# A change to a kernel

A Trainium2 kernel in Tile for eight cores. Each change is traced through the code before it is run; then its result is given, and at the end why.

## The inputs

From the reference program:

~~~python
D_MODEL = 1024
BATCH = 1
SEQ = 512
DEPTH = 1
ROPE_THETA = 10000.0
NORM_EPS = 1e-6
GN_EPS = 1e-5
RET_HEADS = 4
RET_DK = 64
RET_DV = 128
RET_CHUNK = 128
NSA_HEADS = 8
NSA_KV_HEADS = 2
NSA_DK = 64
NSA_GROUP = NSA_HEADS // NSA_KV_HEADS
CMP_BLOCK = 32
CMP_STRIDE = 16
CMP_HID = 256
SLC_BLOCK = 64
SLC_TOPK = 16
SLC_LOCAL = 2
WINDOW = 512
NSA_QBLOCK = 128
SEL_BIG = 1e9
NEG = -1e30
D_RET = RET_HEADS * RET_DV
D_NSA = NSA_HEADS * NSA_DK
D_MIX = D_RET + D_NSA
RET_QK = RET_HEADS * RET_DK
NSA_KV = NSA_KV_HEADS * NSA_DK
NSA_GATES = 3 * NSA_HEADS
SPLITS = [RET_QK, RET_QK, D_RET, D_RET, D_NSA] + [NSA_KV] * 6 + [NSA_GATES]
IN_COLS = sum(SPLITS)
D_FF = 2816
CONV_WIDTH = 3
kernel_name = 'hybrid_retention_nsa_convffn_sandwich'
_drawn_inputs = setup_float32
def setup_float32(seed: int = 0) -> dict:
    key = jax.random.key(0)
    ks = jax.random.split(key, 20)
    L = DEPTH
    def nrm(k, shape, scale):
        return jax.random.normal(k, shape, jnp.float32) * scale
    def gain(k, shape):
        return 1.0 + 0.02 * jax.random.normal(k, shape, jnp.float32)
    return {
        'x': nrm(ks[0], (BATCH, SEQ, D_MODEL), 1.0),
        'norm_mix_pre': gain(ks[1], (L, D_MODEL)),
        'w_in': nrm(ks[2], (L, D_MODEL, IN_COLS), D_MODEL ** -0.5),
        'ret_gn_w': gain(ks[3], (L, D_RET)),
        'cmp_k_pos': nrm(ks[4], (L, CMP_BLOCK, NSA_DK), 0.02),
        'cmp_k_w1': nrm(ks[5], (L, CMP_BLOCK * NSA_DK, CMP_HID), (CMP_BLOCK * NSA_DK) ** -0.5),
        'cmp_k_w2': nrm(ks[6], (L, CMP_HID, NSA_DK), CMP_HID ** -0.5),
        'cmp_v_pos': nrm(ks[7], (L, CMP_BLOCK, NSA_DK), 0.02),
        'cmp_v_w1': nrm(ks[8], (L, CMP_BLOCK * NSA_DK, CMP_HID), (CMP_BLOCK * NSA_DK) ** -0.5),
        'cmp_v_w2': nrm(ks[9], (L, CMP_HID, NSA_DK), CMP_HID ** -0.5),
        'w_out': nrm(ks[10], (L, D_MIX, D_MODEL), D_MIX ** -0.5),
        'norm_mix_post': gain(ks[11], (L, D_MODEL)),
        'norm_ffn_pre': gain(ks[12], (L, D_MODEL)),
        'ffn_w_up': nrm(ks[13], (L, D_MODEL, 2 * D_FF), D_MODEL ** -0.5),
        'ffn_conv': nrm(ks[14], (L, CONV_WIDTH, 2 * D_FF), CONV_WIDTH ** -0.5),
        'ffn_w_down': nrm(ks[15], (L, D_FF, D_MODEL), D_FF ** -0.5),
        'norm_ffn_post': gain(ks[16], (L, D_MODEL)),
    }
def setup_float32(seed=0):
    import zlib
    import numpy as np
    out = dict(_drawn_inputs(seed))
    spreads = {}
    factors = {'ret_gn_w': 3.929,
     'cmp_k_pos': 64.0,
     'cmp_v_pos': 6.579,
     'norm_mix_post': 3.439,
     'norm_ffn_pre': 3.483,
     'norm_ffn_post': 17.482}
    for name, (base, spread) in spreads.items():
        noise = np.random.default_rng([zlib.crc32(name.encode()), seed]).standard_normal(out[name].shape)
        drawn = base * np.exp(spread * noise) if base else spread * noise
        out[name] = __import__('jax').numpy.asarray(drawn.astype(out[name].dtype))
    for name, factor in factors.items():
        out[name] = (out[name] * factor).astype(out[name].dtype)
    return out
def setup_inputs():
    return {k: jnp.asarray(v).astype(jnp.bfloat16) for k, v in setup_float32(0).items()}
~~~

## The kernel

This version passes the check below.

~~~python
from contextlib import ExitStack
import numpy as np
import ml_dtypes
import concourse.bass as bass
from concourse import mybir
from concourse.libnrt import PhysicalAddress, get_dma_mask_from_physical, logical_to_physical_core_id
BF = mybir.dt.bfloat16
F32 = mybir.dt.float32
AF = mybir.ActivationFunctionType
ALU = mybir.AluOpType
AX = mybir.AxisListType
ET = mybir.EngineType
GROUPS = [list(range(8))]
EPS = 1e-6
GN_EPS = 1e-5
NEG = -1e30
def input_shard_spec():
    r4 = ("core_b", "hbm")
    r8 = ("core_a", "core_b", "hbm")
    return {
        "cmp_k_w1": (None, r4, None),
        "cmp_v_w1": (None, r4, None),
        "cmp_k_pos": (None, r4, None),
        "cmp_v_pos": (None, r4, None),
        "ret_gn_w": (None, r8),
    }
def _bf(a):
    return np.ascontiguousarray(np.asarray(a, dtype=np.float32).astype(ml_dtypes.bfloat16))
def _tables():
    inv = 1.0 / (10000.0 ** (np.arange(0, 64, 2, dtype=np.float64) / 64))
    p = np.arange(128)
    t = np.arange(512)
    ang = inv[p % 32][:, None] * t[None, :]
    cs = np.stack([np.cos(ang), np.sin(ang)], 1)
    ret = np.zeros((4, 128, 2, 512))
    for h in range(4):
        lg = np.log(1.0 - 2.0 ** (-5.0 - h))
        f = np.exp(lg * (t - 256.0))
        ret[h, :64] = cs[:64] * f
        ret[h, 64:] = cs[64:] / f * 0.125
    rot = np.zeros((64, 64))
    for d in range(32):
        rot[d + 32, d] = -1.0
        rot[d, d + 32] = 1.0
    q = np.arange(128)
    c = {}
    m1 = np.where(q[None, :] <= q[:, None], 0.0, NEG)
    m01 = np.concatenate([m1, 0 * m1, m1], 1)
    tri = np.where(q[:, None] <= q[None, :], 1.0, 0.0)
    r2 = np.zeros((128, 128))
    r2[:64, :64] = rot
    r2[64:, 64:] = rot
    c["r2"] = r2
    idup = np.zeros((128, 128))
    idup[:64, :64] = np.eye(64)
    idup[:64, 64:] = np.eye(64)
    idup[64:] = idup[:64]
    c["idup"] = idup
    rdup = np.zeros((128, 128))
    rdup[:64, :64] = rot
    rdup[:64, 64:] = rot
    rdup[64:] = rdup[:64]
    c["rdup"] = rdup
    c["m01"] = m01
    c["tri"] = tri
    n = np.arange(32)
    ok = np.zeros((128, 4, 32))
    for i in range(4):
        ok[:, i, :] = ((16 * n + 31)[None, :] <= (128 * i + q)[:, None]) & (n < 31)[None, :]
    c["mc"] = np.where(ok > 0, 0.0, NEG).reshape(128, 128)
    c["ok"] = ok.reshape(128, 128)
    ce = 16 * n + 31
    ca = inv[p % 32][:, None] * ce[None, :]
    c["ccos"] = np.cos(ca)
    c["csin"] = np.sin(ca)
    names = list(c)
    offs, o = {}, 0
    for k in names:
        offs[k] = (o, c[k].shape[1])
        o += c[k].shape[1]
    return _bf(np.concatenate([c[k] for k in names], 1)), offs, _bf(cs.reshape(128, 1024)), _bf(ret.reshape(4, 128, 1024))
def kernel(tc, ins, outs):
    from concourse.masks import make_identity
    nc = tc.nc
    V, S, T, G = nc.vector, nc.scalar, nc.tensor, nc.gpsimd
    const_np, offs, cs_np, ret_np = _tables()
    const_d = nc.inline_tensor(const_np, name="tconst")
    cs_d = nc.inline_tensor(cs_np, name="tcs")
    ret_d = nc.inline_tensor(ret_np, name="tret")
    x = ins["x"][0]
    w_in = ins["w_in"][0].rearrange("(k p) c -> p k c", p=128)
    w_out = ins["w_out"][0]
    w_up = ins["ffn_w_up"][0].rearrange("(k p) c -> p k c", p=128)
    w_dn = ins["ffn_w_down"][0]
    out = outs[0][0]
    with (
        tc.sbuf_pool(name="sb", bufs=1) as sb,
        tc.sbuf_pool(name="wk", bufs=2) as wk,
        tc.tile_pool(name="ps", bufs=1, space=bass.MemoryType.PSUM) as ps,
        tc.manual_schedule(engines={ET.PE, ET.Activation, ET.DVE, ET.Pool, ET.SP}),
        ExitStack() as es,
    ):
        def mm(dt=F32, shape=(128, 512)):
            return ps.tile(list(shape), dt, name="mm", tag="mm", bufs=4)
        def tpb(shape=(128, 1024)):
            return ps.tile(list(shape), BF, name="tp", tag="tp", bufs=2)
        def ob(shape=(128, 512)):
            return ps.tile(list(shape), F32, name="ob", tag="ob", bufs=2)
        hall = sb.tile([128, 8, 124], BF, name="hall")
        stall = sb.tile([128, 8, 24], F32, name="stall")
        rcvR = sb.tile([128, 8, 64], BF, name="rcvR")
        rcvN = sb.tile([128, 8, 64], BF, name="rcvN")
        h2x = [sb.tile([128, 8, 2, 64], BF, name=f"h2a{q}") for q in range(1, 4)]
        h2y = [sb.tile([128, 8, 64], BF, name=f"h2b{hf}") for hf in range(2)]
        rcvF = sb.tile([128, 3, 8, 64], BF, name="rcvF")
        cc = es.enter_context(tc.collective(
            replica_groups=GROUPS, sems=12,
            shared_outs=[hall[:], stall[:], rcvR[:], rcvN[:], *[h[:] for h in h2y + h2x], rcvF[:]],
        ))
        sems = list(cc.sems)
        def gather(dst, src):
            sem = sems.pop()
            cc.wait_inc(sem, cc.remote_dma_broadcast_einops(dst, src, remote_sem=sem, repeat="R p f -> S p R f"),
                        acquire=[dst])
        def a2a(snd, rcv):
            sem = sems.pop()
            cc.wait_inc(sem, cc.remote_dma_broadcast_einops(rcv, snd, remote_sem=sem, rearrange="R p S f -> S p R f"),
                        acquire=[rcv])
        x_sb = [sb.tile([128, 2, 1024], BF, name=f"x_sb{h}", tag=f"f{h}") for h in range(2)]
        for i in range(4):
            nc.sync.dma_start(out=x_sb[i // 2][:, i % 2], in_=x[128 * i:128 * (i + 1), :])
        nw = sb.tile([8, 128], BF, name="nw")
        S.dma_start(out=nw[:], in_=ins["norm_mix_pre"][0].rearrange("(k p) -> k p", p=128))
        posw = sb.tile([8, 128], BF, name="posw")
        S.dma_start(out=posw[:, 0:64], in_=ins["cmp_k_pos"][0])
        S.dma_start(out=posw[:, 64:128], in_=ins["cmp_v_pos"][0])
        dmy = sb.tile([128, 2], F32, name="dmy")
        epst = sb.tile([128, 1], F32, name="epst")
        V.memset(epst[:], EPS)
        S.activation(dmy[:, 0:1], epst[:], AF.Abs_reciprocal_sqrt)
        zt = sb.tile([128, 512], BF, name="zt")
        V.memset(zt[:], 0.0)
        pv = V.partition_id()
        gp = G.partition_id()
        n0 = V.snap((pv // 2) % 2)
        l0 = V.snap((pv % 2) * 8)
        s1 = V.snap(1 - n0)
        p1 = V.snap(pv % 2)
        r2_ = V.snap((pv // 2) * 2)
        lt = T.snap((T.partition_id() % 2) * 8)
        ga = G.snap((gp // 4) * 4)
        gb_ = G.snap((gp // 4) * 4 + 2)
        ident = sb.tile([128, 128], BF, name="ident")
        make_identity(nc, ident[:])
        gepst = sb.tile([128, 1], F32, name="gepst")
        V.memset(gepst[:], GN_EPS)
        one = sb.tile([128, 128], BF, name="one")
        V.memset(one[:], 1.0)
        cst = sb.tile([128, const_np.shape[1]], BF, name="cst")
        def C(nm, rows=128):
            o, n = offs[nm]
            return cst[0:rows, o:o + n]
        pid = nc.sync.partition_id()
        g = pid // 4
        b = (pid // 2) % 2
        p = pid % 2
        rh = pid // 2
        h0 = g * 4 + p * 2 + b
        h1 = g * 4 + p * 2 + 1 - b
        fc = nc.s_assert_within(pid * 384 - ((pid + 1) // 8) * 256, 0, 2432)
        wq = sb.tile([128, 8, 128], BF, name="wq")
        wkk = sb.tile([128, 8, 64], BF, name="wkk")
        wr = sb.tile([128, 8, 128], BF, name="wr")
        wc = sb.tile([128, 8, 128], BF, name="wc")
        wt = sb.tile([128, 8, 195], BF, name="wt")
        wg = sb.tile([128, 8, 24], BF, name="wg")
        def wload(dst, off, n=64):
            nc.sync.dma_start(out=dst, in_=w_in[:, :, bass.ds(off, n)])
        wload(wkk[:], b * 256 + g * 64 + 2304)
        wload(wq[:, :, 0:64], h0 * 64 + 1536)
        wload(wq[:, :, 64:128], h1 * 64 + 1536)
        cs = sb.tile([128, 2, 512], BF, name="cs")
        nc.sync.dma_start(out=cs[:], in_=cs_d[:, :].rearrange("p (a t) -> p a t", a=2))
        ncut = offs["tri"][0]
        nc.sync.dma_start(out=cst[:, 0:ncut], in_=const_d[:, 0:ncut])
        wload(wc[:, :, 0:64], g * 64 + 2048)
        wload(wc[:, :, 64:128], g * 64 + 2176)
        w1 = sb.tile([128, 8, 256], BF, name="w1")
        nc.sync.dma_start(out=w1[0:64], in_=ins["cmp_k_w1"][0].rearrange("(l d) h -> d l h", d=64))
        nc.sync.dma_start(out=w1[64:128], in_=ins["cmp_v_w1"][0].rearrange("(l d) h -> d l h", d=64))
        nc.sync.dma_start(out=cst[:, ncut:], in_=const_d[:, ncut:])
        rcs = sb.tile([128, 2, 512], BF, name="rcs")
        nc.sync.dma_start(
            out=rcs[:], in_=ret_d[bass.ds(rh, 1), :, :].rearrange("o p (a t) -> p (o a) t", a=2)
        )
        wload(wr[:, :, 0:64], rh * 64)
        wload(wr[:, :, 64:128], rh * 64 + 256)
        wload(wg[:], 2816, 24)
        wload(wt[:, :, 0:64], b * 256 + g * 64 + 2432)
        wload(wt[:, :, 64:128], pid * 64 + 512)
        wload(wt[:, :, 131:195], pid * 64 + 1024)
        w2 = sb.tile([128, 2, 2, 64], BF, name="w2")
        nc.sync.dma_start(out=w2[:, 0], in_=ins["cmp_k_w2"][0].rearrange("(m p) c -> p m c", p=128))
        nc.sync.dma_start(out=w2[:, 1], in_=ins["cmp_v_w2"][0].rearrange("(m p) c -> p m c", p=128))
        gn = sb.tile([128, 64], BF, name="gn")
        nc.sync.dma_start(out=gn[:], in_=ins["ret_gn_w"][0:1, :].to_broadcast([128, 64]))
        cw = sb.tile([3, 2, 384], BF, name="cw")
        xo = sb.tile([128, 512], BF, name="xo")
        wb = sb.tile([128, 2, 512], BF, name="wb")
        nf = sb.tile([8, 128], BF, name="nf")
        def late_loads():
            nc.sync.dma_start(
                out=cw[:],
                in_=ins["ffn_conv"][0].rearrange("w (s c) -> w s c", s=2)[:, :, bass.ds(fc, 384)],
            )
            nc.sync.dma_start(out=nf[:], in_=ins["norm_ffn_pre"][0].rearrange("(k p) -> k p", p=128))
            for hf in range(2):
                nc.sync.dma_start(out=xo[64 * hf:64 * hf + 64], in_=x[bass.ds(pid * 64, 64), 512 * hf:512 * hf + 512])
                wbv = wb[64 * hf:64 * hf + 64]
                if hf:
                    wuload(1, 0, None)
                for j, nm in enumerate(("norm_mix_post", "norm_ffn_post")):
                    nc.sync.dma_start(
                        out=wbv[:, j], in_=ins[nm][0:1, 512 * hf:512 * hf + 512].to_broadcast([64, 512]),
                    )
        def warm(n):
            wm = mm()
            for _ in range(n):
                T.matmul(wm[:], zt[:, 0:128], zt[:], start=True, stop=True)
        warm(3)
        nwp = mm(BF, (128, 1024))
        nwT = sb.tile([128, 8], F32, name="nwT")
        ss = sb.tile([128, 4], F32, name="ss")
        hT = sb.tile([128, 8, 512], BF, name="hT", tag="h8")
        def sumsq(i, e):
            junk = wk.tile([128, 1024], BF, name="junk", tag="cv0")
            if e is S:
                S.activation(junk[:], x_sb[i // 2][:, i % 2], AF.Square, accum_out=ss[:, i:i + 1])
            else:
                e.scalar_tensor_tensor(
                    out=junk[:], in0=x_sb[i // 2][:, i % 2], scalar=1.0, in1=x_sb[i // 2][:, i % 2],
                    op0=ALU.mult, op1=ALU.mult, accum_out=ss[:, i:i + 1],
                )
        sumsq(0, V)
        sumsq(1, S)
        y2 = sb.tile([128, 4, 2, 64], BF, name="y2")
        G.memset(y2[:], 0.0)
        rs = sb.tile([128, 4], F32, name="rs")
        dg = sb.tile([128, 4, 128], BF, name="dg")
        def rsdg(h):
            hs = slice(2 * h, 2 * h + 2)
            S.activation(rs[:, hs], ss[:, hs], AF.Abs_reciprocal_sqrt, bias=epst[:], scale=1.0 / 1024)
            G.tensor_tensor(out=dg[:, hs], in0=ident[:].unsqueeze(1).to_broadcast([128, 2, 128]),
                            in1=rs[:, hs].unsqueeze(2).to_broadcast([128, 2, 128]), op=ALU.mult)
        rsdg(0)
        sumsq(2, S)
        sumsq(3, S)
        rsdg(1)
        blk2 = sb.tile([128, 128], F32, name="blk2")
        for hf in range(2):
            r = slice(64 * hf, 64 * hf + 64)
            G.tensor_scalar(out=blk2[r].rearrange("p (a q) -> p a q", a=2),
                            in0=ident[r, r].unsqueeze(1).to_broadcast([64, 2, 64]), scalar1=1.0 / 1024, scalar2=None, op0=ALU.mult)
        for h in range(2):
            tps = [tpb(), tpb()] if h == 0 else [mm(BF, (128, 1024)) for _ in range(3)]
            tvs = [tp[:].rearrange("p (k t) -> p k t", k=4) for tp in tps]
            src = [tvs[2][:, k - 6] if h == 1 and k > 5 else tvs[k // 4][:, k % 4] for k in range(8)]
            for i in (2 * h, 2 * h + 1):
                for k in range(8):
                    T.transpose(src[k][:, 128 * (i - 2 * h):128 * (i - 2 * h + 1)],
                                x_sb[h][:, i % 2, 128 * k:128 * (k + 1)], ident[:])
                if i == 0:
                    T.transpose(nwp[:, 0:8], nw[:], ident[0:8, 0:8])
                    V.tensor_copy(nwT[:], nwp[:, 0:8])
            for k in range(8):
                dst = hT[:, k, 256 * h:256 * h + 256]
                if h == 0 or k < 6:
                    V.tensor_scalar(out=dst, in0=src[k], scalar1=nwT[:, k:k + 1], scalar2=None, op0=ALU.mult)
                else:
                    S.activation(dst, src[k], AF.Copy, scale=nwT[:, k:k + 1])
        def proj(w, n, pt=None, ks=range(8)):
            pt = mm() if pt is None else pt
            for k in ks:
                T.matmul(pt[0:n, :], w[:, k, :], hT[:, k, :], start=(k == 0), stop=(k == 7))
            return pt
        hT16 = hT[:].rearrange("p k (n l) -> p k n l", l=16)
        def cproj(pt, ks):
            for k in ks:
                T.matmul(pt[:, 0:256].rearrange("p (n l) -> p n l", l=8), wc[:, k, :], hT16[:, k, :, bass.ds(lt, 8)],
                         start=(k == 0), stop=(k == 7))
        def xcopy(pt, n):
            xb = wk.tile([128, 512], BF, name="xb", tag="xb")
            S.copy(xb[0:n], pt[0:n, :])
            return xb
        def ropeab(xb, n, tab):
            ab = wk.tile([128, 2, 512], BF, name="ab", tag="cv1")
            V.tensor_mul(ab[0:n, 0], xb[0:n], tab[0:n, 0])
            V.tensor_mul(ab[0:n, 1], xb[0:n], tab[0:n, 1])
            return ab
        vNR = sb.tile([128, 4, 128], BF, name="vNR")
        vN = vNR[:, :, 0:64]
        vR = vNR[:, :, 64:128]
        gr = sb.tile([128, 4, 67], F32, name="gr")
        gth = sb.tile([128, 4, 67], F32, name="gth")
        sg = sb.tile([128, 4, 64], F32, name="sg")
        gg = (pv // 4) * 4 + (pv % 2) * 2
        gb = (pv // 2) % 2
        def gatecols():
            goffs = [(gb + 1) * 8 + gg + gb, (gb + 1) * 8 + gg + 1 - gb, gg + gb]
            for j, go in enumerate(goffs):
                V.tensor_copy(wt[:, :, 128 + j:129 + j], wg[:, :, bass.ds(V.snap(go), 1)])
        def tokproj(h, pt=None, only=None):
            pt = mm() if pt is None else pt
            pw = pt[:, 0:390].rearrange("p (i c) -> p i c", i=2)
            for ii in range(2) if only is None else (only,):
                i = 2 * h + ii
                for k in range(8):
                    T.matmul(pw[:, ii], hT[:, k, 128 * i:128 * i + 128], wt[:, k, :], start=(k == 0), stop=(k == 7))
            return pw
        def tokevac(h, pw):
            sl = slice(2 * h, 2 * h + 2)
            rsl = rs[:, sl].unsqueeze(2)
            V.tensor_mul(gr[:, sl], pw[:, :, 128:195], rsl.to_broadcast([128, 2, 67]))
            V.tensor_mul(vNR[:, sl], pw[:, :, 0:128], rsl.to_broadcast([128, 2, 128]))
        def tokgate(h):
            sl = slice(2 * h, 2 * h + 2)
            S.activation(gth[:, sl], gr[:, sl], AF.Tanh, scale=0.5)
            V.scalar_tensor_tensor(out=sg[:, sl], in0=gth[:, sl, 3:67], scalar=1.0, in1=gr[:, sl, 3:67],
                                   op0=ALU.add, op1=ALU.mult)
        negm = sb.tile([128, 4, 2], F32, name="negm")
        rsum = sb.tile([128, 4, 2], F32, name="rsum")
        sviews, pbs, pTs = {}, {}, {}
        def scores01():
            scs = [ob(), ob()]
            for h in range(2):
                T.matmul(scs[h][:, 0:384], ident[:], C("m01"), start=True, stop=False, skip_group_check=True)
            for i, o in ((0, 0), (1, 128)):
                for h in range(2):
                    hs = slice(64 * h, 64 * h + 64)
                    T.matmul(scs[h][:, o:o + 128 * i + 128], qT[hs, 128 * i:128 * i + 128], kT[hs, 0:128 * i + 128],
                             start=False, stop=True, skip_group_check=True)
            sviews[0] = [scs[h][:, 0:128] for h in range(2)]
            sviews[1] = [scs[h][:, 128:384] for h in range(2)]
        def scores(i):
            L = 128 * (i + 1)
            scs = [mm(), mm()] if i == 2 else [ob(), ob()]
            for h in range(2):
                hs = slice(64 * h, 64 * h + 64)
                T.matmul(scs[h][:, 0:L], qT[hs, 128 * i:L], kT[hs, 0:L], start=True, stop=False, skip_group_check=True)
            for h in range(2):
                T.matmul(scs[h][:, 128 * i:L], ident[:], C("m01")[:, 0:128], start=False, stop=True, skip_group_check=True)
            sviews[i] = [scs[h][:, 0:L] for h in range(2)]
        def smax(i):
            for h in range(2):
                V.tensor_reduce(out=negm[:, i, h:h + 1], in_=sviews[i][h], axis=AX.X, op=ALU.max, negate=True)
        def sexp(i):
            pb = sb.tile([128, 2, 128 * (i + 1)], BF, name=f"pb{i}")
            pbs[i] = pb
            for h in range(2):
                S.activation(pb[:, h], sviews[i][h], AF.Exp, bias=negm[:, i, h:h + 1], accum_out=rsum[:, i, h:h + 1])
        def ptrans(i):
            L = 128 * (i + 1)
            tp = tpb()
            tv = tp[:, 0:2 * L].rearrange("p (h k) -> p h k", h=2)
            for h in range(2):
                for j in range(i + 1):
                    T.transpose(tv[:, h, 128 * j:128 * j + 128], pbs[i][:, h, 128 * j:128 * j + 128], ident[:])
            pT = sb.tile([128, 2, L], BF, name=f"pT{i}")
            pTs[i] = pT
            if i < 3:
                V.tensor_copy(pT[:], tv)
            return lambda e, h: (e.copy if e is S else e.tensor_copy)(pT[:, h], tv[:, h])
        def pvmm(i):
            for h in range(2):
                for j in range(i + 1):
                    T.matmul(oN[h][:, i], pTs[i][:, h, 128 * j:128 * j + 128], vN[:, j], start=(j == 0), stop=(j == i))
        def combine(s_, n):
            pm = mm()
            T.matmul(pm[:, 0:n], blk2[:], s_, start=True, stop=True)
            return pm
        def rsqrt(src, nm, bias=True):
            sd = sb.tile([128, 1], F32, name=f"sd{nm}")
            S.activation(sd[:], src, AF.Abs_reciprocal_sqrt, bias=epst[:] if bias else 0.0)
            return sd
        ppos = tpb((128, 8))
        T.transpose(ppos[:], posw[:], ident[0:8, 0:8])
        posT = sb.tile([128, 8], BF, name="posT")
        qT = sb.tile([128, 512], BF, name="qT")
        kT = sb.tile([128, 512], BF, name="kT")
        pk_ = mm()
        rp = mm()
        for _ in range(4):
            T.matmul(rp[:], zt[:, 0:128], zt[:], start=True, stop=True)
        for k in range(8):
            o = 64 * (k % 2)
            T.matmul(pk_[o:o + 64, :], wkk[:, k, :], hT[:, k, :], start=(k < 2), stop=(k >= 6))
            if k == 4:
                T.matmul(rp[:], one[:], dg[:].rearrange("p i t -> p (i t)"), start=True, stop=True)
        rbc = sb.tile([128, 512], BF, name="rbc")
        V.tensor_copy(posT[:], ppos[:])
        V.tensor_copy(rbc[:], rp[:])
        csr = sb.tile([128, 2, 512], BF, name="csr")
        V.tensor_mul(csr[:], cs[:], rbc[:].unsqueeze(1).to_broadcast([128, 2, 512]))
        xbk = xcopy(pk_, 128)
        S.activation(dmy[:, 1:2], epst[:], AF.Exp)
        abk = ropeab(xbk, 128, csr)
        rcr = sb.tile([128, 2, 512], BF, name="rcr")
        G.tensor_tensor(out=rcr[:], in0=rcs[:], in1=rbc[:].unsqueeze(1).to_broadcast([128, 2, 512]), op=ALU.mult)
        pq = proj(wq, 128)
        pc_ = mm()
        cproj(pc_, range(2))
        pr = mm()
        T.matmul(pr[:], C("idup"), abk[:, 0], start=True, stop=False)
        T.matmul(pr[:], C("rdup"), abk[:, 1], start=False, stop=True)
        xbq = xcopy(pq, 128)
        S.copy(kT[:], pr[:])
        abq = ropeab(xbq, 128, csr)
        cproj(pc_, range(2, 8))
        pr = mm()
        T.matmul(pr[:], ident[:], abq[:, 0], start=True, stop=False)
        T.matmul(pr[:], C("r2"), abq[:, 1], start=False, stop=True)
        S.activation(qT[:], pr[:], AF.Copy, scale=0.125)
        kvc = sb.tile([128, 32, 8], BF, name="kvc")
        V.tensor_mul(kvc[:], pc_[:, 0:256].rearrange("p (n l) -> p n l", l=8),
                     rbc[:].rearrange("p (n l) -> p n l", l=16)[:, :, bass.ds(l0, 8)])
        blk = sb.tile([128, 8, 31], BF, name="blk")
        V.tensor_tensor(
            out=blk[:].rearrange("p l n -> p n l"),
            in0=kvc[:, bass.ds(n0, 31), :],
            in1=posT[:].unsqueeze(1).to_broadcast([128, 31, 8]), op=ALU.add,
        )
        hk = ps.tile([128, 512], F32, name="hk", tag="tp", bufs=2)
        hv = ps.tile([128, 512], F32, name="hv", tag="tp", bufs=2)
        for m in range(2):
            for l in range(8):
                T.matmul(hk[:, 31 * m:31 * m + 31], w1[0:64, l, 128 * m:128 * m + 128], blk[0:64, l, :],
                         start=(l == 0), stop=(l == 7))
                T.matmul(hv[:, 31 * m:31 * m + 31], w1[64:128, l, 128 * m:128 * m + 128], blk[64:128, l, :],
                         start=(l == 0), stop=(l == 7))
        hpart = sb.tile([128, 124], BF, name="hpart")
        S.copy(hpart[:, 0:62], hk[:, 0:62])
        S.copy(hpart[:, 62:124], hv[:, 0:62])
        gather(hall[:], hpart[:])
        scores01()
        smax(0)
        prr = proj(wr, 128, ks=range(3))
        sexp(0)
        smax(1)
        sexp(1)
        scores(2)
        proj(wr, 128, prr, range(3, 8))
        gatecols()
        smax(2)
        sexp(2)
        xbr = xcopy(prr, 128)
        wo = sb.tile([128, 8, 1024], BF, name="wo")
        G.tensor_copy(wo[0:1, 0:8:4, 0:1], hpart[0:1, 0:1].unsqueeze(1).to_broadcast([1, 2, 1]))
        for q in range(2):
            nc.sync.dma_start(out=wo[:, 4 * q:4 * q + 4], in_=w_out[512 * q:512 * q + 512, :].rearrange("(k p) c -> p k c", p=128))
        wu = sb.tile([128, 8, 2, 384], BF, name="wu")
        def wuload(hf, s, src):
            if src is not None:
                G.tensor_copy(wu[0:1, 4 * hf:4 * hf + 1, s, 0:1], src)
            nc.sync.dma_start(
                out=wu[:, 4 * hf:4 * hf + 4, s],
                in_=w_up[:, 4 * hf:4 * hf + 4, bass.ds(fc + 2816 * s, 384)],
            )
        for s in range(2):
            wuload(0, s, None)
        late_loads()
        wd = sb.tile([128, 22, 1024], BF, name="wd")
        w_dt = w_dn.rearrange("(t p) c -> p t c", p=128)
        waves = (2, 0, 1)
        senders = (8, 7, 7)
        def dtile(u, R):
            return 3 * R + waves[u] if R < 7 else 21
        def wdload(u, q, src):
            ts = [dtile(u, R) for R in (2 * q, 2 * q + 1) if R < senders[u]]
            sl = slice(ts[0], ts[-1] + 1, ts[1] - ts[0] if len(ts) > 1 else 1)
            G.tensor_copy(wd[0:1, ts[0]:ts[0] + 1, 0:1], src)
            nc.sync.dma_start(out=wd[:, sl], in_=w_dt[:, sl])
        ptrans(0)
        scores(3)
        smax(3)
        sexp(3)
        abr = ropeab(xbr, 128, rcr)
        pw0 = tokproj(0)
        ptrans(1)
        pr = mm()
        T.matmul(pr[:], ident[:], abr[:, 0], start=True, stop=False)
        T.matmul(pr[:], C("r2"), abr[:, 1], start=False, stop=True)
        hx = sb.tile([128, 4, 31], F32, name="hx")
        hxv = hx[:].rearrange("p a n -> p (a n)")
        h2s = sb.tile([128, 2, 124], F32, name="h2s")
        G.tensor_tensor(out=h2s[:], in0=hall[:, bass.ds(ga, 2), :], in1=hall[:, bass.ds(gb_, 2), :], op=ALU.add)
        G.tensor_tensor(out=hxv, in0=h2s[:, 0], in1=h2s[:, 1], op=ALU.add)
        hu = sb.tile([128, 4, 31], F32, name="hu")
        hid = sb.tile([128, 4, 32], BF, name="hid")
        G.memset(hid[:], 0.0)
        G.tensor_tensor(out=hu[:], in0=hx[:], in1=hx[:], op=ALU.mult)
        G.tensor_scalar(out=hu[:], in0=hu[:], scalar1=0.044715, scalar2=1.0, op0=ALU.mult, op1=ALU.add)
        G.tensor_tensor(out=hu[:], in0=hu[:], in1=hx[:], op=ALU.mult)
        S.activation(hu[:], hu[:], AF.Tanh, scale=0.7978845608028654)
        rqT = sb.tile([64, 512], BF, name="rqT")
        rkT = sb.tile([64, 512], BF, name="rkT")
        S.copy(rkT[:], pr[64:128, :])
        S.copy(rqT[:], pr[0:64, :])
        V.scalar_tensor_tensor(out=hid[:, :, 0:31], in0=hu[:], scalar=1.0, in1=hx[:], op0=ALU.add, op1=ALU.mult)
        tokevac(0, pw0)
        tokgate(0)
        pw1 = mm()
        tokproj(1, pw1, 0)
        cb = mm()
        pk, pv_, pk2 = cb[0:64, 0:32], cb[0:32, 32:96], cb[0:64, 96:128]
        psc = cb[:, 128:256]
        for m in range(2):
            T.matmul(pk, w2[:, 0, m, :], hid[:, m, :], start=(m == 0), stop=(m == 1))
        for m in range(2):
            T.matmul(pv_, hid[:, 2 + m, :], w2[:, 1, m, :], start=(m == 0), stop=(m == 1))
        kab = sb.tile([64, 2, 32], BF, name="kab")
        V.tensor_mul(kab[:, 0], pk, C("ccos", 64))
        V.tensor_mul(kab[:, 1], pk, C("csin", 64))
        vc = sb.tile([32, 64], BF, name="vc")
        S.activation(vc[:], pv_, AF.Copy, scale=0.5)
        pw1 = tokproj(1, pw1, 1)
        ptrans(2)
        T.matmul(pk2, ident[0:64, 0:64], kab[:, 0], start=True, stop=False)
        T.matmul(pk2, C("r2", 64)[:, 0:64], kab[:, 1], start=False, stop=True)
        kcT = sb.tile([64, 32], BF, name="kcT")
        S.activation(kcT[:], pk2, AF.Copy, scale=0.5)
        oNC = ob()
        oN = [None, oNC[:, 0:256].rearrange("p (i d) -> p i d", i=4)]
        oC = oNC[:, 256:512].rearrange("p (i d) -> p i d", i=4)
        oRb = ob()
        oR = oRb[:, 0:256].rearrange("p (i d) -> p i d", i=4)
        tokevac(1, pw1)
        pd = mm()
        for i in range(4):
            T.matmul(pd[:, 128 * i:128 * i + 128], rkT[:, 128 * i:128 * i + 128], rqT[:, 128 * i:128 * i + 128],
                     start=True, stop=True)
        pa = mm()
        T.matmul(pa[:, 0:384], rkT[:, 0:128], rqT[:, 128:512], start=True, stop=True)
        pscv = psc.rearrange("p (i n) -> p i n", i=4)
        T.matmul(psc, ident[:], C("mc"), start=True, stop=False, skip_group_check=True)
        for i in range(4):
            T.matmul(pscv[:, i], qT[0:64, 128 * i:128 * i + 128], kcT[:], start=False, stop=True, skip_group_check=True)
        pt3copy = ptrans(3)
        cm = sb.tile([128, 4], F32, name="cm")
        V.tensor_reduce(out=cm[:], in_=pscv, axis=AX.X, op=ALU.max)
        cx = sb.tile([128, 4, 32], F32, name="cx")
        V.tensor_tensor(out=cx[:], in0=pscv, in1=cm[:].unsqueeze(2).to_broadcast([128, 4, 32]), op=ALU.subtract)
        ao = sb.tile([128, 6, 128], BF, name="ao")
        S.copy(ao[:, 0:3], pa[:, 0:384].rearrange("p (i k) -> p i k", i=3))
        ce = sb.tile([128, 4, 32], BF, name="ce")
        S.activation(ce[:], cx[:], AF.Exp)
        ad = sb.tile([128, 4, 128], BF, name="ad")
        V.tensor_mul(ad[:], pd[:].rearrange("p (i k) -> p i k", i=4), C("tri").unsqueeze(1).to_broadcast([128, 4, 128]))
        V.tensor_mul(ce[:], ce[:], C("ok").rearrange("p (i n) -> p i n", i=4))
        tokgate(1)
        gat = sb.tile([128, 4, 3], F32, name="gat")
        G.tensor_scalar(out=gat[:], in0=gth[:, :, 0:3], scalar1=0.5, scalar2=0.5, op0=ALU.mult, op1=ALU.add)
        coef = sb.tile([128, 4, 2], F32, name="coef")
        V.reciprocal(coef[:], rsum[:])
        G.tensor_tensor(out=coef[:], in0=coef[:], in1=gat[:, :, 0:2], op=ALU.mult)
        gnf = sb.tile([128, 64], F32, name="gnf")
        G.tensor_scalar(out=gnf[:], in0=gn[:], scalar1=-0.5, scalar2=None, op0=ALU.mult)
        sgn = sb.tile([128, 4, 64], F32, name="sgn")
        G.tensor_tensor(out=sgn[:], in0=sg[:], in1=gnf[:].unsqueeze(1).to_broadcast([128, 4, 64]), op=ALU.mult)
        csum = sb.tile([128, 4], F32, name="csum")
        V.tensor_reduce(out=csum[:], in_=ce[:], axis=AX.X, op=ALU.add)
        pt3copy(V, 0)
        pc = mm()
        T.matmul(pc[:, 0:256], rkT[:, 128:256], rqT[:, 256:512], start=True, stop=True)
        T.matmul(pc[:, 256:384], rkT[:, 256:384], rqT[:, 384:512], start=True, stop=True)
        S.copy(ao[:, 3:6], pc[:, 0:384].rearrange("p (i k) -> p i k", i=3))
        pt3copy(S, 1)
        oN[0] = mm()[:, 0:256].rearrange("p (i d) -> p i d", i=4)
        pvmm(0)
        pvmm(1)
        pvmm(2)
        tp = tpb((32, 512))
        for i in range(4):
            T.transpose(tp[:, 128 * i:128 * i + 128], ce[:, i], ident[:])
        pcT = sb.tile([32, 512], BF, name="pcT")
        V.tensor_scalar(out=csum[:], in0=csum[:], scalar1=1e-30, scalar2=None, op0=ALU.max)
        V.tensor_copy(pcT[:], tp[:])
        V.reciprocal(csum[:], csum[:])
        aidx = {(0, 1): 0, (0, 2): 1, (0, 3): 2, (1, 2): 3, (1, 3): 4, (2, 3): 5}
        for i in range(4):
            for j in range(i):
                T.matmul(oR[:, i], ao[:, aidx[(j, i)]], vR[:, j], start=(j == 0), stop=False)
            T.matmul(oR[:, i], ad[:, i], vR[:, i], start=(i == 0), stop=True)
        st = sb.tile([128, 4, 6], F32, name="st")
        for i in range(4):
            V.bn_stats(out=st[:, i], in_=oR[:, i])
        V.tensor_mul(csum[:], csum[:], gat[:, :, 2])
        gather(stall[:], st[:].rearrange("p i s -> p (i s)"))
        wuload(1, 1, st[0:1, 0, 0:1].unsqueeze(1))
        y0 = sb.tile([128, 4, 64], F32, name="y0")
        def y0mul(i):
            S.activation(y0[:, i], oN[0][:, i], AF.Copy, scale=coef[:, i, 0:1])
        pvmm(3)
        for i in range(4):
            T.matmul(oC[:, i], pcT[:, 128 * i:128 * i + 128], vc[:], start=True, stop=True)
        for i in range(4):
            y0mul(i)
        S.activation(dmy[:, 0:1], epst[:], AF.Abs_reciprocal_sqrt)
        bc = lambda c: c.unsqueeze(2).to_broadcast([128, 4, 64])
        y1 = sb.tile([128, 4, 2, 64], BF, name="y1")
        yc = sb.tile([128, 4, 64], F32, name="yc")
        osg = sb.tile([128, 4, 64], F32, name="osg")
        V.tensor_mul(osg[:], oR, sgn[:])
        V.tensor_mul(y1[:, :, bass.ds(s1, 1), :].rearrange("p i o d -> p i (o d)"), oN[1], bc(coef[:, :, 1]))
        V.tensor_mul(yc[:], oC, bc(csum[:]))
        V.tensor_add(y1[:, :, bass.ds(n0, 1), :].rearrange("p i o d -> p i (o d)"), yc[:], y0[:])
        tp = tpb((128, 32))
        cwT = sb.tile([128, 6, 3], F32, name="cwT")
        tpv = tp[:, 0:24].rearrange("p (j w) -> p j w", j=6)
        nfp = tp[:, 24:32]
        nfT = sb.tile([128, 2, 4], F32, name="nfT")
        for q in range(6):
            T.transpose(tpv[:, q, 0:3], cw[:, q // 3, 128 * (q % 3):128 * (q % 3) + 128], ident[0:3, 0:3])
        T.transpose(nfp, nf[:], ident[0:8, 0:8])
        warm(3)
        yT = sb.tile([128, 2, 8, 64], BF, name="yT")
        tp = tpb((128, 512))
        for i in range(4):
            T.transpose(tp[:, 128 * i:128 * i + 128], y1[:, i].rearrange("p h d -> p (h d)"), ident[:])
        mv = sb.tile([128, 4, 2], F32, name="mv")
        for i in range(4):
            V.bn_aggr(out=mv[:, i], in_=stall[:, bass.ds(r2_, 2), 6 * i:6 * i + 6])
        grs = sb.tile([128, 4], F32, name="grs")
        S.activation(grs[:], mv[:, :, 1], AF.Abs_reciprocal_sqrt, bias=gepst[:])
        S.copy(yT[:, 0].rearrange("p s t -> p (s t)"), tp[:])
        a2a(yT[:, 0], rcvN[:])
        warm(5)
        yr = sb.tile([128, 4, 64], F32, name="yr")
        for i in range(4):
            V.scalar_tensor_tensor(out=yr[:, i], in0=sgn[:, i], scalar=mv[:, i, 0:1], in1=osg[:, i],
                                   op0=ALU.mult, op1=ALU.subtract)
        for h in range(2):
            hs = slice(2 * h, 2 * h + 2)
            V.tensor_mul(y2[:, hs, bass.ds(p1, 1), :].rearrange("p i o d -> p i (o d)"), yr[:, hs],
                         grs[:, hs].unsqueeze(2).to_broadcast([128, 2, 64]))
            tp = mm(BF, (128, 1024))
            for i in range(2):
                T.transpose(tp[:, 128 * i:128 * i + 128], y2[:, 2 * h + i].rearrange("p h d -> p (h d)"), ident[:])
            dst = yT[:, 1, 4 * h:4 * h + 4].rearrange("p s t -> p (s t)")
            if h == 0:
                S.copy(dst, tp[:, 0:256])
            else:
                V.tensor_copy(dst, tp[:, 0:256])
        a2a(yT[:, 1], rcvR[:])
        V.tensor_copy(cwT[:], tpv[:, :, 0:3])
        V.tensor_copy(nfT[:].rearrange("p h k -> p (h k)"), nfp)
        sx = sb.tile([128, 1], F32, name="sx")
        jx = wk.tile([128, 512], BF, name="jx", tag="xb")
        S.activation(jx[:], xo[:], AF.Square, accum_out=sx[:])
        warm(1)
        for j, q in ((0, 0), (0, 1), (0, 2)):
            wdload(j, q, yT[0:1, 1, 0:1, 0:1])
        def zero2():
            rr = [ob(), ob()]
            for r_ in rr:
                T.matmul(r_[:, 0:256], zt[:, 0:128], zt[:, 0:256], start=True, stop=False, skip_group_check=True)
            return rr
        def rowmm(rr, lhsT, w, stop):
            for c in range(2):
                for hf in range(2):
                    o = 512 * hf + 256 * c
                    T.matmul(rr[c][64 * hf:64 * hf + 64, 0:256], lhsT, w[:, o:o + 256],
                             start=False, stop=stop, skip_group_check=True)
        res = zero2()
        ysum = sb.tile([128, 4, 64], BF, name="ysum")
        rn = rcvN[:].rearrange("p (g b q) t -> p g b q t", g=2, b=2)
        V.tensor_add(ysum[:].rearrange("p (g q) t -> p g q t", g=2), rn[:, :, 0], rn[:, :, 1])
        for k in range(4):
            rowmm(res, ysum[:, k], wo[:, 4 + k], False)
        rsumT = sb.tile([128, 4, 64], BF, name="rsumT")
        rr2 = rcvR[:].rearrange("p (k o) t -> p k o t", o=2)
        V.tensor_add(rsumT[:], rr2[:, :, 0], rr2[:, :, 1])
        for k in range(4):
            rowmm(res, rsumT[:, k], wo[:, k], k == 3)
        pmx = combine(sx[:], 1)
        warm(3)
        s3 = sb.tile([128, 4], F32, name="s3")
        sq = wk.tile([128, 512], BF, name="sq", tag="xb")
        mw = sb.tile([128, 512], F32, name="mw")
        for c in range(2):
            cl, cr = slice(256 * c, 256 * c + 256), slice(256 - 256 * c, 512 - 256 * c)
            S.activation(sq[:, cl], res[c][:, 0:256], AF.Square, accum_out=s3[:, c:c + 1])
            V.tensor_mul(mw[:, cr], res[1 - c][:, 0:256], wb[:, 0, cr])
        sq = wk.tile([128, 512], BF, name="sq", tag="xb")
        S.activation(sq[:], mw[:], AF.Square, accum_out=s3[:, 2:3])
        m3 = sb.tile([128, 1], F32, name="m3")
        jx = wk.tile([128, 512], BF, name="jx", tag="xb")
        V.scalar_tensor_tensor(out=jx[:], in0=mw[:], scalar=2.0, in1=xo[:], op0=ALU.mult, op1=ALU.mult,
                               accum_out=s3[:, 3:4])
        V.tensor_scalar(out=m3[:], in0=pmx[:, 0:1], scalar1=EPS, scalar2=None, op0=ALU.add)
        pmb = mm()
        pma = mm()
        for c in range(2):
            T.matmul(pma[:, 0:1], blk2[:], s3[:, c:c + 1], start=(c == 0), stop=(c == 1))
        ra = sb.tile([128, 1], F32, name="ra")
        S.activation(ra[:], pma[:, 0:1], AF.Abs_reciprocal_sqrt, bias=epst[:])
        T.matmul(pmb[:, 0:2], blk2[:], s3[:, 2:4], start=True, stop=True)
        warm(3)
        z = sb.tile([128, 512], BF, name="z")
        t3 = sb.tile([128, 1], F32, name="t3")
        def zhalf(a):
            V.scalar_tensor_tensor(out=z[:, a:a + 256], in0=mw[:, a:a + 256], scalar=ra[:], in1=xo[:, a:a + 256],
                                   op0=ALU.mult, op1=ALU.add)
        zhalf(0)
        V.tensor_scalar(out=t3[:], in0=pmb[:, 0:1], scalar1=ra[:], scalar2=pmb[:, 1:2], op0=ALU.mult, op1=ALU.add)
        zhalf(256)
        rb = sb.tile([128, 1], F32, name="rb")
        S.activation(rb[:], t3[:], AF.Abs_reciprocal_sqrt, bias=m3[:], scale=ra[:])
        dgb = sb.tile([128, 128], BF, name="dgb")
        V.tensor_scalar(out=dgb[:], in0=ident[:], scalar1=rb[:], scalar2=None, op0=ALU.mult)
        S.activation(dmy[:, 1:2], epst[:], AF.Gelu_apprx_tanh)
        phs = [mm(), mm()]
        h2 = sb.tile([128, 4, 128], BF, name="h2")
        for k in range(4):
            ksl = slice(128 * k, 128 * k + 128)
            T.matmul(phs[k // 2][:, 128 * (k % 2):128 * (k % 2) + 128], z[:, ksl], dgb[:], start=True, stop=True)
        for hf in range(2):
            hs = slice(64 * hf, 64 * hf + 64)
            V.tensor_scalar(out=h2[:, 0, hs], in0=phs[0][:, hs], scalar1=nfT[:, hf, 0:1], scalar2=None, op0=ALU.mult)
            gather(h2y[hf][:], h2[:, 0, hs])
        for k in range(1, 4):
            V.tensor_mul(h2[:, k].rearrange("p (h t) -> p h t", h=2),
                         phs[k // 2][:, 128 * (k % 2):128 * (k % 2) + 128].rearrange("p (h t) -> p h t", h=2),
                         nfT[:, :, k:k + 1].to_broadcast([128, 2, 64]))
            gather(h2x[k - 1][:].rearrange("p r m t -> p r (m t)"), h2[:, k])
        def h2v(q, hf):
            return h2y[hf][:] if q == 0 else h2x[q - 1][:, :, hf, :]
        x2 = sb.tile([128, 512], F32, name="x2")
        V.scalar_tensor_tensor(out=x2[:], in0=mw[:], scalar=ra[:], in1=xo[:], op0=ALU.mult, op1=ALU.add)
        warm(5)
        for j, q in ((0, 3), (1, 0), (1, 1), (1, 2)):
            wdload(j, q, h2[0:1, 3:4, 0:1])
        aT = sb.tile([128, 3, 8, 64], BF, name="aT")
        res2 = zero2()
        def up_mm(pu, j, s, q, hfs=(0, 1)):
            for hf in hfs:
                T.matmul(pu[:, :].rearrange("p (r t) -> p r t", r=8), wu[:, 4 * hf + q, s, 128 * waves[j]:128 * waves[j] + 128],
                         h2v(q, hf), start=(q == 0 and hf == 0), stop=(q == 3 and hf == 1))
        def conv(j, s, pu):
            tap = lambda w_: cwT[:, 3 * s + waves[j], w_:w_ + 1]
            if s == 1:
                cv = wk.tile([128, 512], BF, name="cvv", tag="cv1")
                t1 = wk.tile([128, 512], BF, name="t1", tag="xb")
                t0 = wk.tile([128, 512], BF, name="t0", tag="xb")
                S.activation(cv[:], pu[:, :], AF.Copy, scale=tap(2))
                S.activation(t1[:, 1:512], pu[:, 0:511], AF.Copy, scale=tap(1))
                S.activation(t0[:, 2:512], pu[:, 0:510], AF.Copy, scale=tap(0))
                V.tensor_add(cv[:, 1:512], cv[:, 1:512], t1[:, 1:512])
                V.tensor_add(cv[:, 2:512], cv[:, 2:512], t0[:, 2:512])
                return cv
            cv = wk.tile([128, 512], F32, name="cv0", tag="cv0")
            S.activation(cv[:], pu[:, :], AF.Copy, scale=tap(2))
            V.scalar_tensor_tensor(out=cv[:, 1:512], in0=pu[:, 0:511], scalar=tap(1),
                                   in1=cv[:, 1:512], op0=ALU.mult, op1=ALU.add)
            V.scalar_tensor_tensor(out=cv[:, 2:512], in0=pu[:, 0:510], scalar=tap(0),
                                   in1=cv[:, 2:512], op0=ALU.mult, op1=ALU.add)
            return cv
        def gelu(j, cv):
            ge = wk.tile([128, 512], BF, name="ge", tag="ge")
            S.activation(ge[:], cv[:], AF.Gelu_apprx_tanh)
            return ge
        def tail(j, cg):
            tap = lambda w_: cwT[:, 3 + waves[j], w_:w_ + 1]
            av = aT[:, j].rearrange("p s t -> p (s t)")
            cv = wk.tile([128, 512], BF, name="cvv", tag="cv1")
            t1 = wk.tile([128, 512], BF, name="t1", tag="xb")
            t0 = wk.tile([128, 512], BF, name="t0", tag="xb")
            vs = []
            for c in range(2):
                pu = mm()
                vs.append(pu)
                for q in range(4):
                    for hf in range(2):
                        T.matmul(pu[:, 0:256].rearrange("p (r t) -> p r t", r=4), wu[:, 4 * hf + q, 1, 128 * waves[j]:128 * waves[j] + 128],
                                 h2v(q, hf)[:, 4 * c:4 * c + 4, :], start=(q == 0 and hf == 0), stop=(q == 3 and hf == 1))
            A, B = slice(0, 256), slice(256, 512)
            def scaled(dst, c, d):
                e_ = min(256, 512 - 256 * c - d)
                S.activation(dst[:, 256 * c + d:256 * c + d + e_], vs[c][:, 0:e_], AF.Copy, scale=tap(2 - d))
            def add(lo, hi, t_):
                V.tensor_add(cv[:, lo:hi], cv[:, lo:hi], t_[:, lo:hi])
            scaled(cv, 0, 0)
            scaled(t1, 0, 1)
            scaled(t0, 0, 2)
            scaled(cv, 1, 0)
            ge = gelu(j, cg)
            add(1, 257, t1)
            add(2, 258, t0)
            V.scalar_tensor_tensor(out=cv[:, 257:512], in0=vs[1][:, 0:255], scalar=tap(1),
                                   in1=cv[:, 257:512], op0=ALU.mult, op1=ALU.add)
            scaled(t0, 1, 2)
            V.tensor_mul(av[:, A], ge[:, A], cv[:, A])
            add(258, 512, t0)
            V.tensor_mul(av[:, B], ge[:, B], cv[:, B])
        def up(j):
            pus = [mm(), mm()] if j < 2 else [mm()]
            if j == 0:
                for hf in range(2):
                    for s in range(2):
                        up_mm(pus[s], j, s, 0, (hf,))
                for q in range(1, 4):
                    for s in range(2):
                        up_mm(pus[s], j, s, q)
            else:
                for s in range(len(pus)):
                    for q in range(4):
                        up_mm(pus[s], j, s, q)
            if j < 2:
                cg, cv = [conv(j, s, pus[s]) for s in range(2)]
                ge = gelu(j, cg)
                V.tensor_mul(aT[:, j].rearrange("p s t -> p (s t)"), ge[:], cv[:])
            else:
                tail(j, conv(j, 0, pus[0]))
            a2a(aT[:, j], rcvF[:, j])
            for t_, q in {0: ((1, 3), (2, 0), (2, 3)), 1: ((2, 1), (2, 2)), 2: ()}[j]:
                wdload(t_, q, aT[0:1, j, 0:1, 0:1])
        fa = [sb.tile([128, 4, 512], BF, name=f"fa{d}", tag=f"f{d}") for d in range(2)]
        for d in range(2):
            G.memset(fa[d][:], 0.0)
        def down(j):
            for R in range(senders[j]):
                rowmm(res2, rcvF[:, j, R], wd[:, dtile(j, R)], j == 2 and R == senders[j] - 1)
        up(0)
        up(1)
        up(2)
        down(0)
        down(1)
        S.activation(dmy[:, 0:1], epst[:], AF.Abs_reciprocal_sqrt)
        down(2)
        sc_ = sb.tile([128, 2], F32, name="sc_")
        sq = wk.tile([128, 512], BF, name="sq", tag="xb")
        fw = sb.tile([128, 512], F32, name="fw")
        for c in range(2):
            S.activation(sq[:, 256 * c:256 * c + 256], res2[c][:, 0:256], AF.Square, accum_out=sc_[:, c:c + 1])
        for c in range(2):
            V.tensor_mul(fw[:, 256 * c:256 * c + 256], res2[c][:, 0:256], wb[:, 1, 256 * c:256 * c + 256])
        pm = mm()
        for c in range(2):
            T.matmul(pm[:, 0:1], blk2[:], sc_[:, c:c + 1], start=(c == 0), stop=(c == 1))
        rc = rsqrt(pm[:, 0:1], "c")
        fo = [sb.tile([128, 256], BF, name=f"fo{c}") for c in range(2)]
        for c in range(2):
            cl = slice(256 * c, 256 * c + 256)
            V.scalar_tensor_tensor(out=fo[c][:], in0=fw[:, cl], scalar=rc[:], in1=x2[:, cl], op0=ALU.mult, op1=ALU.add)
        es.close()
        def phys(k, node):
            return logical_to_physical_core_id(k, node)
        fh = [[fa[d][:, :, 256 * c:256 * c + 256] for d in range(2)] for c in range(2)]
        with tc.collective(replica_groups=GROUPS, shared_outs=[f[:] for f in fa], sems=4) as cf:
            rv = list(cf.sems)
            for arm in tc.SwitchCoreId([ET.Pool], n=128):
                me = arm.logical % 8
                base = arm.logical - me
                ps = [phys(base + r, arm.node_id_4) for r in range(8)]
                assert ps[me] == arm.pa.phys
                to = PhysicalAddress.from_phys(ps[0])
                masks = [get_dma_mask_from_physical(q_, ps[0]) for q_ in ps]
                for c in range(2):
                    cf.remote_dma(fh[c][me // 4][:, me % 4], fo[c][:], remote_sem=rv[2 * c + me // 4],
                                  pid=to.pnc, routing_id=to.rid, dma_engine_mask=masks[me])
                if me == 0:
                    for d in range(2):
                        for c in range(2):
                            cf.wait_inc(rv[2 * c + d], sum(m_.bit_count() for m_ in masks[4 * d:4 * d + 4]), acquire=[fh[c][d]])
        outv = out.rearrange("(r t) c -> t r c", t=64)
        for d, hf, a, b_ in ((0, 0, 0, 256), (0, 1, 0, 256), (0, 0, 256, 512), (0, 1, 256, 512), (1, 0, 0, 512), (1, 1, 0, 512)):
            nc.sync.dma_start(out=outv[:, 4 * d:4 * d + 4, 512 * hf + a:512 * hf + b_],
                              in_=fa[d][64 * hf:64 * hf + 64, :, a:b_])
~~~

## The check

Each version is built for the chip and then run in the instruction-level simulator with its race detector on. The run must end, and the outputs must be finite and agree with the reference within bounds. A version can fail by a data race, a semaphore race, a deadlock, NaN or inf, wrong values, a read of memory that it has not written, or a refusal by the build. The simulator fills memory that was never written with NaN and refuses most reads of bytes that still belong to an earlier tile. Tile gives a tile its slot at its first write; tiles of one tag take their slots in the order in which the code first writes them, while other ready work may be reordered; a deadlock over slots is found when the kernel is built. The race detector takes semaphore waits and drains, with what follows from them, as order. Queue order serves between TensorE's matmuls and transposes, except in the row-tile case below; on another engine it does not order a compute instruction's write after an earlier compute instruction's read, whatever the distance. It also counts as data races, when nothing orders them, two engines on one PSUM bank and 32-partition quadrant, reads included; two matmuls from different row tiles of one tiling mode into one bank and quadrant; and two Pool instructions in which different Q7 cores both read or both write the same 16 partitions, the cores being counted from each operand's start partition. A wait on an engine's compute instruction covers its earlier compute instructions. Most reads of SBUF or PSUM bytes last written under another tensor's name are refused, padding included.

## Change 1, to the kernel above

~~~diff
--- before.py
+++ after.py
@@ -823,9 +823,6 @@
             a2a(aT[:, j], rcvF[:, j])
             for t_, q in {0: ((1, 3), (2, 0), (2, 3)), 1: ((2, 1), (2, 2)), 2: ()}[j]:
                 wdload(t_, q, aT[0:1, j, 0:1, 0:1])
-        fa = [sb.tile([128, 4, 512], BF, name=f"fa{d}", tag=f"f{d}") for d in range(2)]
-        for d in range(2):
-            G.memset(fa[d][:], 0.0)
         def down(j):
             for R in range(senders[j]):
                 rowmm(res2, rcvF[:, j, R], wd[:, dtile(j, R)], j == 2 and R == senders[j] - 1)
@@ -854,8 +851,9 @@
         es.close()
         def phys(k, node):
             return logical_to_physical_core_id(k, node)
-        fh = [[fa[d][:, :, 256 * c:256 * c + 256] for d in range(2)] for c in range(2)]
-        with tc.collective(replica_groups=GROUPS, shared_outs=[f[:] for f in fa], sems=4) as cf:
+        fb = [nc.dram_tensor(f"fb{d}", (256, 1024), BF) for d in range(2)]
+        fv = [f[:, :].rearrange("t (h c) -> h t c", h=2) for f in fb]
+        with tc.collective(replica_groups=GROUPS, shared_outs=[f[:, :] for f in fb], sems=4) as cf:
             rv = list(cf.sems)
             for arm in tc.SwitchCoreId([ET.Pool], n=128):
                 me = arm.logical % 8
@@ -865,13 +863,17 @@
                 to = PhysicalAddress.from_phys(ps[0])
                 masks = [get_dma_mask_from_physical(q_, ps[0]) for q_ in ps]
                 for c in range(2):
-                    cf.remote_dma(fh[c][me // 4][:, me % 4], fo[c][:], remote_sem=rv[2 * c + me // 4],
+                    cf.remote_dma(fv[me // 4][:, 64 * (me % 4):64 * (me % 4) + 64, 256 * c:256 * c + 256], fo[c][:],
+                                  remote_sem=rv[2 * c + me // 4],
                                   pid=to.pnc, routing_id=to.rid, dma_engine_mask=masks[me])
                 if me == 0:
                     for d in range(2):
                         for c in range(2):
-                            cf.wait_inc(rv[2 * c + d], sum(m_.bit_count() for m_ in masks[4 * d:4 * d + 4]), acquire=[fh[c][d]])
-        outv = out.rearrange("(r t) c -> t r c", t=64)
-        for d, hf, a, b_ in ((0, 0, 0, 256), (0, 1, 0, 256), (0, 0, 256, 512), (0, 1, 256, 512), (1, 0, 0, 512), (1, 1, 0, 512)):
-            nc.sync.dma_start(out=outv[:, 4 * d:4 * d + 4, 512 * hf + a:512 * hf + b_],
-                              in_=fa[d][64 * hf:64 * hf + 64, :, a:b_])
+                            cf.wait_inc(rv[2 * c + d], sum(m_.bit_count() for m_ in masks[4 * d:4 * d + 4]),
+                                        acquire=[fv[d][:, :, 256 * c:256 * c + 256]])
+        outv = out.rearrange("t (h c) -> t h c", h=2)
+        for d in range(2):
+            for c in range(2):
+                cl = slice(256 * c, 256 * c + 256)
+                nc.sync.dma_start(out=outv[256 * d:256 * d + 256, :, cl],
+                                  in_=fb[d][:, :].rearrange("t (h c) -> t h c", h=2)[:, :, cl])
~~~

### Trace

1. Hunks in order.
- Hunk 1 deletes both `fa` tiles ([128, 4, 512] BF, tags `f0` and `f1`, shared with `x_sb`) and the two `G.memset(fa[d][:], 0.0)`.
- Hunk 2 drops `fh`. It adds DRAM tensors `fb0` and `fb1` of shape (256, 1024), views `fv[d]` of shape [2, 256, 512], and `shared_outs=[f[:, :] for f in fb]`.
- Hunk 3 moves the `remote_dma` destination to a DRAM slice and keeps `remote_sem=rv[2 * c + me // 4]`.
- Hunk 3 also changes `acquire` to `fv[d][:, :, 256 * c:256 * c + 256]`, and replaces six SBUF-to-DRAM stores by four DRAM-to-DRAM copies.

2. Hunk 1, space and tags. The tiles took 4·512·2 = 4096 bytes per partition each, as did `x_sb` at 2·1024·2 = 4096. Removing them adds no SBUF. Tags `f0` and `f1` now hold only `x_sb`, so no release of `x_sb` is awaited. Pool loses two memsets that ran after the `wdload` copies; no other line read their result except the collective and the stores. Space closes.

3. Hunk 1, the value the memsets supplied. On core 0 all of `fa` was later overwritten: senders 0..3 fill `fa[0][:, 0..3]`, and senders 4..7 fill `fa[1][:, 0..3]`. On cores 1..7 the memsets were the only writers, because every arm sends to `ps[0]`. The question carried to step 8 is what takes that role for `fb`.

4. Hunk 2, addressing. `f[:, :].rearrange("t (h c) -> h t c", h=2)` makes element (h, t, c) sit at t·1024 + 512h + c. A sender's `fo[c]` has partition 64·hf + t and 256 columns.
- me=0, c=0: destination h 0..1, rows 0..63, columns 0..255.
- me=3, c=1: `fv[0]`, rows 192..255, columns 256..511 of each half.
- me=7, c=1: `fv[1]`, rows 192..255, columns 256..511.
Each sender and c covers 2·64·256 = 32768 elements, equal to 128·256. Iterating the destination as h, then t, then column matches partition 64h + t, then column. Per `fb[d]`, four senders and two c give 8·32768 = 262144 = 256·1024, so core 0's buffers are complete with no overlap. Values on core 0 close.

5. Hunk 3, operand legality. The destination is [2, 64, 256] and the source is [128, 256]: equal in elements, unequal in rank. Does the builder require equal shapes? `remote_dma`'s definition is omitted, so this stays a residual risk. The SBUF side is plain: dim 0 has 128 partitions, and columns are contiguous at 512 bytes. The Trainium skill's page on debugging hangs counts a remote DMA into HBM as a real form of remote write, so the memory itself is not excluded. The destination's slowest dimension is now 2. The skill's DMA page makes the engine count follow from the slowest dimensions of both sides, but here the call supplies `dma_engine_mask=masks[me]` explicitly, and whether the increment count changes lies in the omitted code.

6. Semaphores. `rv` has four entries: index 2c + me//4.
- me=0: rv[0] at c=0, rv[2] at c=1.
- me=4: rv[1] and rv[3].
- me=7: rv[1] and rv[3].
The wait for d=0, c=0 is on `rv[2 * c + d]` = rv[0], with the sum of bit counts of masks[0..3]; for d=1, c=1 it is rv[3] with masks[4..7]. Every increment aimed at a semaphore belongs to its one wait's group of four senders. Index and count are unchanged, and a partial total cannot satisfy the wait. No semaphore race follows.

7. Hunk 3, order of the copies on core 0. The copy for d=0, c=1 reads rows 0..255, both halves, columns 256..511 of `fb[0]`. The acquire for that pair names the same set: [2, 256, 256] at the same offsets. Copy output is `outv[256d:256d+256, :, cl]`, shape [256, 2, 256], equal to the input view's shape. d and c partition `out` into four disjoint pieces, so no two copies write one byte. The acquire covers what the copy reads; the dependency from Pool to SP for a raw DRAM tensor rests on Tile's access tracking, which acts on that named region. No unordered access is shown.

8. Hunk 3 on cores 1..7. The stores lie outside the `SwitchCoreId` loop and outside any `if me == 0`, so each core issues all four. On core 1, who writes `fb0` before `in_=fb[d][:, :]...[:, :, cl]`? Candidates: `nc.dram_tensor(f"fb{d}", (256, 1024), BF)` gives no contents; no memset or load names `fb`; core 1's own `remote_dma` uses `pid=to.pnc`, with `to` built from `ps[0]`; every other core's does the same. The arm for me=1 has no `wait_inc`. Core 1's `fb0` therefore has zero writers, and its first copy reads 256·2·256 elements of never-written memory. Core 4 and core 7 run alike. Before the change the same stores read zeros from the memsets.

9. Does declaring `shared_outs` write the buffers? It lists regions that peers may write, and the passing version still had both memsets for tiles listed there. Nothing printed gives `fb` contents on those cores. Does the copy avoid the read? No: it is unconditional and takes the full region. By the check, never-written memory holds NaN and a read of memory not written fails; if let through, the same NaN would go into `out` on seven cores.

10. Weighing. Core 0's data, semaphore counts and copy extents are consistent. The rank mismatch in `remote_dma` might draw a refusal, but no printed line decides it. The unwritten `fb` read on cores 1..7 holds on every schedule, since it follows from the destinations alone and not from timing. The forecast is a failure by reading memory never written, with NaN in the output as its close neighbour; a pass remains possible only if DRAM contents on the non-root cores go unchecked.

Verdict before the run: it reads memory that it has not written, or goes out of bounds (chance of passing: 30 in 100).

### Result

The version produced NaN or inf.

~~~text
concourse.bass_interp.WorkerFailure: Worker process crashed during simulation: 2 (exit code 1), 3 (exit code 1), 5 (exit code 1), 6 (exit code 1), 7 (exit code 1)
Worker 2 raised bass_rust.NonfiniteError: fb0 has 131072 nan elements, 100%
(The other workers' errors are in this exception's `raised`, and on stderr.)
~~~

## Trying a fix

Step 8 found this fault: the 131072 nan elements are the 256·2·256 that one copy reads from `fb0`, wholly unwritten on worker 2. This repair supplies the zeros of the deleted memsets on every core, before the collective exposes `fb`, so `zt` is stored there.

~~~diff
--- before.py
+++ after.py
@@ -824,4 +824,9 @@
             for t_, q in {0: ((1, 3), (2, 0), (2, 3)), 1: ((2, 1), (2, 2)), 2: ()}[j]:
                 wdload(t_, q, aT[0:1, j, 0:1, 0:1])
+        fb = [nc.dram_tensor(f"fb{d}", (256, 1024), BF) for d in range(2)]
+        for d in range(2):
+            for r in range(2):
+                for h in range(2):
+                    nc.sync.dma_start(out=fb[d][128 * r:128 * r + 128, 512 * h:512 * h + 512], in_=zt[:])
         def down(j):
             for R in range(senders[j]):
@@ -852,5 +857,4 @@
         def phys(k, node):
             return logical_to_physical_core_id(k, node)
-        fb = [nc.dram_tensor(f"fb{d}", (256, 1024), BF) for d in range(2)]
         fv = [f[:, :].rearrange("t (h c) -> h t c", h=2) for f in fb]
         with tc.collective(replica_groups=GROUPS, shared_outs=[f[:, :] for f in fb], sems=4) as cf:
~~~

Eight stores of 128·512 zeros fill both buffers of 262144 elements on every core, so cores 1 to 7 copy zeros as before the change. They use no new SBUF. The risk is order on core 0: the collective must hold the peers' writes until the zero stores have landed, and Tile must track this raw DRAM tensor for that and for the final copies. A data race is the main alternative; a pass is somewhat likelier. Chance of passing: 62 in 100.

The patched version passed the check.

The run confirms that zeros stored on every core clear the NaN, and that the final copies and peers' writes draw no race after them; it was not run on a chip. The patch cures the fault and keeps the DRAM gather. It gives up only the removal of the zero fill: eight stores replace two memsets, and on core 0 the gather overwrites them all. The try supplies more than it needs: with the final copies issued on every core, only cores 1 to 7 need the zeros. That the collective holds peers' writes back rests on left-out code.

## Why change 1 failed

The deciding rule comes from the check: memory that was never written holds NaN. Declaring `fb` in `shared_outs` or `acquire` writes nothing. On cores 1..7 the arm announces no count; a read after the join waits for the largest total of any arm, but the join pads the others up to it, so the copies go ahead without data. Before the change `G.memset(fa[d][:], 0.0)` protected them.

On a chip the other cores would copy leftover DRAM bytes into their outputs, where the patched version stores zeros; nothing printed shows core 0's result harmed.

The trace in hindsight. The forecast was right about the cause, but step 10 misplaced the report: "The forecast is a failure by reading memory never written, with NaN in the output as its close neighbour". The run raised `NonfiniteError`, so NaN came first.

Step 8 decided it, with step 3 preparing it by asking what takes the memsets' role for `fb`.

Step 5 left open the rank mismatch and the increment count, both in left-out code. The patched version keeps that `remote_dma` and its counts and passes, so neither trips this check. Step 7's reliance on tracking of the raw DRAM tensor also stands in the patched version, which leans on it once more, for the order of the zero stores. Step 2 is wrong in one detail without effect on the result: the memsets did not run after all the `wdload` copies, because they stand before the calls `up(0)` and `up(1)`, which issue the last five.

To carry over. When a gather that lands on one core moves from a memset tile to a new DRAM buffer, check on every other core who writes that buffer before any store issued outside the root's branch reads it.
